# A change to a kernel

A Trainium2 kernel in raw Bass. Each change is traced through the code before it is run; then its result is given, and at the end why.

## The inputs

From the reference program:

~~~python
D_MODEL = 1024
BATCH = 1
SEQ = 1024
DEPTH = 1
DEC_BATCH = 8
DEC_SEQ = 4
PAST_LEN = 8192
PAGE_SIZE = 128
D_CONV = D_MODEL // 2
CONV_WIDTH = 31
GLA_HEADS = 4
GLA_DK = D_MODEL // 8
GLA_DV = D_MODEL // 4
GLA_RANK = 16
GLA_GATE_NORM = 16.0
GLA_CHUNK = 16
QK_W = GLA_HEADS * GLA_DK
V_W = GLA_HEADS * GLA_DV
N_GROUPS = 4
EXPERTS_PER_GROUP = 8
N_EXPERTS = N_GROUPS * EXPERTS_PER_GROUP
TOP_K = 2
D_EXPERT = D_MODEL // 2
ROUTE_BLOCK = 128
EPS = 1e-6
IN_SPLITS = (2 * D_CONV, QK_W, QK_W, V_W, V_W, GLA_RANK, D_MODEL, D_MODEL)
IN_WIDTH = sum(IN_SPLITS)
kernel_name = "hybrid_conv_gla_hiermoe_step"
_drawn_inputs = setup_inputs
def setup_inputs(seed: int = 0) -> dict:
    key = jax.random.key(seed)
    ks = jax.random.split(key, 32)
    f32 = jnp.float32
    nrm = lambda k, shape, s: jax.random.normal(k, shape, f32) * s
    L_ = DEPTH
    return {
        "x_prompt": nrm(ks[0], (BATCH, SEQ, D_MODEL), 1.0),
        "x_sample": nrm(ks[1], (DEC_BATCH, DEC_SEQ, D_MODEL), 1.0),
        "state_conv": nrm(ks[2], (L_, DEC_BATCH, CONV_WIDTH - 1, D_CONV), 0.5),
        "state_gla": nrm(ks[3], (L_, DEC_BATCH, GLA_HEADS, GLA_DK, GLA_DV), 0.3),
        "norm_mix": 1.0 + nrm(ks[4], (L_, D_MODEL), 0.02),
        "w_in": nrm(ks[5], (L_, D_MODEL, IN_WIDTH), D_MODEL ** -0.5),
        "b_gates": nrm(ks[6], (L_, 2 * D_MODEL), 0.02),
        "w_gla_gate_up": nrm(ks[7], (L_, GLA_RANK, QK_W), GLA_RANK ** -0.5),
        "b_gla_gate_up": nrm(ks[8], (L_, QK_W), 0.1),
        "conv_dw": nrm(ks[9], (L_, CONV_WIDTH, D_CONV), CONV_WIDTH ** -0.5),
        "conv_db": nrm(ks[10], (L_, D_CONV), 0.02),
        "conv_ln_g": 1.0 + nrm(ks[11], (L_, D_CONV), 0.02),
        "conv_ln_b": nrm(ks[12], (L_, D_CONV), 0.02),
        "w_conv_out": nrm(ks[13], (L_, D_CONV, D_MODEL), D_CONV ** -0.5),
        "gla_norm_g": 1.0 + nrm(ks[14], (L_, V_W), 0.02),
        "w_gla_out": nrm(ks[15], (L_, V_W, D_MODEL), V_W ** -0.5),
        "w_out": nrm(ks[16], (L_, D_MODEL, D_MODEL), D_MODEL ** -0.5),
        "norm_ffn": 1.0 + nrm(ks[17], (L_, D_MODEL), 0.02),
        "w_router_group": nrm(ks[18], (L_, D_MODEL, N_GROUPS), D_MODEL ** -0.5),
        "b_router_group": nrm(ks[19], (L_, N_GROUPS), 0.01),
        "w_router_expert": nrm(ks[20], (L_, D_MODEL, N_EXPERTS), D_MODEL ** -0.5),
        "b_router_expert": nrm(ks[21], (L_, N_EXPERTS), 0.01),
        "w_expert_gate": nrm(ks[22], (L_, N_EXPERTS, D_MODEL, D_EXPERT), D_MODEL ** -0.5),
        "w_expert_up": nrm(ks[23], (L_, N_EXPERTS, D_MODEL, D_EXPERT), D_MODEL ** -0.5),
        "w_expert_down": nrm(ks[24], (L_, N_EXPERTS, D_EXPERT, D_MODEL), D_EXPERT ** -0.5),
        "norm_final": 1.0 + nrm(ks[25], (D_MODEL,), 0.02),
    }
def setup_inputs(seed=0):
    import zlib
    import numpy as np
    out = dict(_drawn_inputs(seed))
    spreads = {}
    factors = {'b_gates': 4.414,
     'conv_ln_b': 12.061,
     'gla_norm_g': 14.589,
     'b_router_group': 13.693,
     'b_router_expert': 15.347,
     'norm_final': 22.025,
     'conv_db': 3.282,
     'conv_ln_g': 12.45,
     'norm_ffn': 4.253}
    for name, (base, spread) in spreads.items():
        noise = np.random.default_rng([zlib.crc32(name.encode()), seed]).standard_normal(out[name].shape)
        drawn = base * np.exp(spread * noise) if base else spread * noise
        out[name] = __import__('jax').numpy.asarray(drawn.astype(out[name].dtype))
    for name, factor in factors.items():
        out[name] = (out[name] * factor).astype(out[name].dtype)
    return out
~~~

## The kernel

This version passes the check below. Parts that the changes do not touch are left out, as marked.

~~~python
from contextlib import ExitStack
import concourse.bass as bass
from concourse import mybir
F32 = mybir.dt.float32
FR = mybir.dt.float32r
I32 = mybir.dt.int32
U32 = mybir.dt.uint32
I8 = mybir.dt.int8
ALU = mybir.AluOpType
ACT = mybir.ActivationFunctionType
AX_X = mybir.AxisListType.X
P = 128
# ... lines 13 to 16 left out
def hybrid_layer(nc, a, o):
    SEQ, D = a["x_prompt"].shape[1:]
    NB, NS = a["x_sample"].shape[:2]
    CW = a["conv_dw"].shape[1]
    DC = a["conv_dw"].shape[2]
    _, _, H, DK, DV = a["state_gla"].shape
# ... lines 23 to 27 left out
    S_T = NB * NS
    T = SEQ + S_T
    KC = D // P
    CC = DC // P
    FC = DE // P
    NCH = SEQ // P
    NT = NCH + 1
    BLK = T // 3
    LV = 7
# ... lines 37 to 39 left out
    PAD = CW - 1
    UP = PAD + SEQ
    US = PAD + NS
    UW = UP + NB * US
    assert D == 1024 and T % 3 == 0 and BLK <= 512 and DK == P and DV == 256 and DE == 512
# ... lines 45 to 60 left out
    with ctx:
# ... lines 62 to 82 left out
        O_Y = O_C + 4 * KC * T
        O_G = O_Y + 4 * CC * T
# ... lines 85 to 93 left out
        n_samples = at("n_samples", O_M + 8 * KB2, [P, KC, 2 * S_T], FR)
        mixT = at("mixT", O_A, [P, KC, T])
        uo = at("uo", O_C, [P, KC, T])
        ybuf = at("ybuf", O_Y, [P, CC, T])
        gwork = at("gwork", O_G, [P, LV * H * P])
# ... lines 99 to 148 left out
        wraw = [[at(f"wraw{s}_{KINDS[k]}", W_AT[s][k], [P, SLOT]) for k in range(3)] for s in range(2)]
        wL = [[at(f"wL{s}_{KINDS[k]}", W_AT[s][k], [P, SLOT], FR) for k in range(3)] for s in range(2)]
        wH = [at("wH_gate", O_A, [P, SLOT], FR), at("wH_up", O_A + R16, [P, SLOT], FR),
              at("wH_down", O_B, [P, SLOT], FR)]
        xeH = at("xeH", O_G, [P, 2, KC, P], FR)
        xeL = at("xeL", O_M + 4 * KB2, [P, 2, KC, P], FR)
        mtab = at("mtab", O_G + 2 * 4 * KC * P, [P, 4 * 256])
        hidTH = at("hidTH", O_Y + R16 // 2, [P, FC, P], FR)
        hidTL = at("hidTL", O_Y + R16 // 2 + KB2, [P, FC, P], FR)
        fbuf = at("fbuf", O_A, [P, 2, NT, D])
        def flat(t):
            n = len(t.shape)
            if n == 2:
                return t[:, :]
            if n == 3:
                return t[:, :, :].rearrange("p a b -> p (a b)")
            return t[:, :, :, :].rearrange("p a b c -> p (a b c)")
        qkb = [qkbuf[:, b] for b in range(2)]
        ggate = [flat(gwork)[:, T * b:T * (b + 1)] for b in range(2)]
        xt = [flat(uo)[:, D * t:D * (t + 1)] for t in range(NCH)] + [flat(ybuf)[:, 0:D]]
        xn = [vrbuf[:, b, :] for b in range(2)]
        xjunk = flat(ybuf)[:, 3 * D:4 * D]
        u = flat(uo)[:, 0:CC * UW].rearrange("p (c w) -> p c w", w=UW)
        oT = uo
# ... lines 173 to 178 stand in the diff
        newc = flat(gwork)[:, T:T + CC * NB * PAD].rearrange("p (c n) -> p c n", c=CC)
        sq = [flat(uo)[:, CC * UW + CC * BLK * b:CC * UW + CC * BLK * (b + 1)].rearrange("p (c t) -> p c t", c=CC)
              for b in range(2)]
        st = [stage[:, b, :] for b in range(2)]
        st3 = [flat(stage)[:, 512 * b:512 * (b + 1)] for b in range(4)]
        alow = alow_t[0:RANK, :]
        wup = flat(ybuf)[0:RANK, D:D + QK]
        nmix = onorm[:, :]
        prow = flat(kdn)[0:P, 0:P]
        dwrow = flat(kdn)[0:P, P:2 * P]
        scrow = [flat(ybuf)[:, 2 * D:2 * D + 512], flat(ybuf)[:, 2 * D + 512:3 * D]]
        vch = [vrbuf[:, b, :] for b in range(2)]
        rch = vrbuf[:, 2, :]
        s0buf = [s0_t[:, b, :] for b in range(4)]
        rp = flat(state)
        wr = rp[:, 0:KC * (NG + NE)].rearrange("p (k n) -> p k n", k=KC)
        br = rp[:, 288:324]
        iota_e, iota_g, upper = rp[:, 332:364], rp[:, 364:396], rp[:, 428:556]
        eps_t = small[:, 0:1]
        ss = [small[:, 1:2], small[:, 2:3]]
        rstd = [small[:, 3:4], small[:, 4:5]]
        ss4 = small[:, 5:9]
        rstd4 = small[:, 9:13]
        jidx = small[:, 13:14]
# ... lines 203 to 205 left out
        bk = [t[:, :] for t in banks]
# ... lines 207 to 233 left out
        vr_ready = sem("vr_ready")
        staged = sem("staged")
        spilled = [sem(f"spilled{b}") for b in range(3)]
# ... lines 237 to 243 left out
        conv_made = sem("conv_made")
        mean_var_ready = sem("mean_var_ready")
        centred_normed = sem("centred_normed")
        squared_std = sem("squared_std")
# ... lines 248 to 322 left out
        def rows(t):
            return P if t < NCH else S_T
# ... lines 325 to 330 left out
        NU = 3 * CC
# ... lines 332 to 334 left out
        VRJ = 4 * NT
        xg = [flat(stage)[:, D * b:D * (b + 1)] for b in range(2)]
        yo = [flat(ybuf)[:, D * b:D * (b + 1)] for b in range(2)]
        sgate = flat(ybuf)[:, 3 * D:3 * D + DE]
        hid = flat(ybuf)[:, 3 * D + DE:4 * D]
# ... lines 340 to 397 left out
        def load_w(sp, kind, e, s):
            w = a[("w_expert_gate", "w_expert_up", "w_expert_down")[kind]]
            if isinstance(e, int):
                src = w[0, e].rearrange("(p k) n -> p (k n)", p=P)
            else:
                src = w[0, bass.ds(e, 1)].rearrange("e (p k) n -> p (e k n)", p=P)
            sp.dma_start(wraw[s][kind][:, :], src).then_inc(mw_loaded[s][kind], 16)
        def lev_qem():
            return flat(gwork)[:, 0:NB * H * S_T].rearrange("p (b h t) -> p b h t", b=NB, h=H)
        def lev_kdm():
            return [flat(gwork)[:, 1024 + 512 * b:1536 + 512 * b] for b in range(2)]
        def new_state(dve, b):
# ... lines 410 to 412 left out
            for h in range(H):
                last = dve.scalar_tensor_tensor(
                    st[b % 2][:, h * DV:(h + 1) * DV], s0buf[b % 4][:, h * DV:(h + 1) * DV],
                    ebuf[:, h, b * NS + NS - 1:b * NS + NS], bk[h // 2][:, DV * (h % 2):DV * (h % 2 + 1)],
                    ALU.mult, ALU.add)
            last.then_inc(snew_made, 1)
        def pick(dve, t, r, mp):
            lg = bk[6]
            dve.tensor_tensor(gl[0:r, 0:NG], lg[0:r, 0:NG], br[0:r, 0:NG], ALU.add)
            dve.tensor_tensor(el[0:r, :], lg[0:r, NG:NG + NE], br[0:r, NG:NG + NE], ALU.add)
# ... lines 423 to 432 left out
            dve.tensor_tensor(el[0:r, :], el[0:r, :], off[0:r, :], ALU.add)
# ... lines 434 to 444 left out
            dve.tensor_tensor(mp[0:r, 2, :], mp[0:r, 0, :], mp[0:r, 1, :], ALU.add).then_inc(group_expert_pick, 1)
        def pair_weights(dve, t, r):
            dve.wait_ge(gsum_etop_made, 2 * t + 2)
            dve.reciprocal(psel[0:r, :], gsum[0:r, :])
            dve.tensor_scalar(sume[0:r, :], etop[0:r, :], 1.0, None, ALU.add)
# ... lines 450 to 476 left out
        def third(j):
            return slice(j * BLK, (j + 1) * BLK)
# ... lines 479 to 482 left out
        def vr_spilled(m):
            return 16 * ((2 * NU + m) // 3 + 1)
        def u_parts(c, n):
            b0 = 3 * (n % 2)
            t2 = SEQ - 2 * BLK
            return [(u[:, c, PAD:PAD + BLK], bk[b0][:, 0:BLK]),
                    (u[:, c, PAD + BLK:PAD + 2 * BLK], bk[b0 + 1][:, 0:BLK]),
                    (u[:, c, PAD + 2 * BLK:UP], bk[b0 + 2][:, 0:t2]),
                    (u[:, c, UP:UW].rearrange("p (b w) -> p b w", w=US)[:, :, PAD:US],
                     bk[b0 + 2][:, t2:BLK].rearrange("p (b s) -> p b s", s=NS))]
        block = ctx.enter_context(nc.Block())
        @block.sync
        def _(sp):
# ... lines 496 to 528 left out
            for b in range(3):
                sp.wait_ge(spilled[b], 16 * (2 * NU // 3))
# ... lines 531 to 534 left out
            for b in range(3):
                sp.wait_ge(spilled[b], 16 * ((2 * NU + VRJ) // 3))
# ... lines 537 to 551 left out
            load_qkb(0, slice(SEQ, T), S_T)
            load_v(0, slice(SEQ, T), S_T)
# ... lines 554 to 560 left out
            def load_wo(k):
                dst = wo_raw[k % 4][:, :] if k >= CC else wo_in[:, k, 0:D]
                sp.dma_start(dst, a["w_out"][0][k * P:(k + 1) * P, :]).then_inc(wo_loaded[k % 4], 16)
# ... lines 564 to 571 left out
            load_r(slice(SEQ, T), S_T)
# ... lines 573 to 658 left out
            for t in range(NT):
                sp.wait_ge(f_made, t + 1)
                dst = o["y_prompt"][0, t * P:t * P + P, :] if t < NCH else o["y_sample"].rearrange("b s d -> (b s) d")
                sp.dma_start(dst, fo[t][0:rows(t), :]).then_inc(f_out, 16)
# ... lines 663 to 665 left out
        def _(pool):
            pool.memset(ident[:, :], 0.0).then_inc(const_step, 1)
            pool.memset(mean_w[:, :], 1.0 / DC).then_inc(const_step, 1)
# ... lines 669 to 708 left out
            def spill_unit(w, x, h, j):
                pool.wait_ge(staged, NU * w + x + 1)
                pool.dma_start(qkb_scr[w, h, :, j * BLK:(j + 1) * BLK], st3[x % 3][:, 0:BLK]) \
                    .then_inc(spilled[x % 3], 16)
            for x in range(NU):
                spill_unit(0, x, x % CC, x // CC)
                if x == 5:
                    pool.wait_ge(xn_made, NT)
                    pool.dma_start(wal_raw[:, :, :], w_in[:, C_A:C_A + P].rearrange("(k p) n -> p k n", p=P)) \
                        .then_inc(early_loaded, 16)
                    pool.memset(u[:, :, 0:PAD], 0.0).then_inc(const_ready, 1)
            for h in range(H):
                pool.wait_ge(b_made, h + 1)
                pool.dma_start(qkb_scr[2, h], absz[h % 2]).then_inc(b_spilled[h % 2], 16)
            pool.wait_ge(u_made, CC)
            pool.wait_ge(sc_taken, 1)
            for b in range(2):
                pool.wait_ge(b_spilled[b], 16 * (H // 2))
            us = u[:, :, UP:UW].rearrange("p c (b w) -> p c b w", w=US)
            for c in range(CC):
                last = pool.tensor_copy(newc[:, c, :].rearrange("p (b w) -> p b w", w=PAD), us[:, c, :, NS:US])
            last.then_inc(newc_made, 1)
            for x in range(NU):
                spill_unit(1, x, x // 3, x % 3)
            def newc_store(x):
                pool.wait_ge(newc_staged, x + 1)
                dst = o["new_conv_prompt"][0, 0] if x == 0 else \
                    o["new_conv_sample"][0, 4 * x - 4:4 * x].rearrange("b w c -> (b w) c")
                pool.dma_start(dst, st3[3][0:PAD if x == 0 else 4 * PAD, :]).then_inc(state_out, 16)
            for m in range(VRJ):
# ... lines 739 to 745 stand in the diff
                    .then_inc(spilled[m % 3], 16)
                if m in NEWC_JOB:
                    newc_store(NEWC_JOB.index(m))
            pool.wait_ge(slab_done, 8)
            pool.memset(attn[:, :, :], 0.0).then_inc(const_ready, 1)
            with pool.Fori(0, NCH) as c:
                for k in range(2):
                    pool.wait_ge(gate_taken, c * 6 + (3 * k + 5))
                    pool.dma_start(gate_scr[bass.ds(c * 2 + k, 1)].rearrange("a p t -> (a p) t"), st[k]) \
                        .then_inc(st_spilled[k], 16)
            pool.wait_ge(s_made, NCH + 1)
            pool.dma_start(o["new_gla_prompt"][0, 0].rearrange("h k v -> k h v"), state[:, :, :]).then_inc(state_out, 16)
            for b in range(NB):
                pool.wait_ge(snew_made, b + 1)
                pool.dma_start(o["new_gla_sample"][0, b].rearrange("h k v -> k h v"),
                               st[b % 2][:, 0:D].rearrange("p (h v) -> p h v", h=H)).then_inc(snew_out[b % 2], 16)
            pool.wait_ge(state_out, 4 * 16)
            pool.dma_start(wr[:, :, 0:NG], a["w_router_group"][0].rearrange("(p k) n -> p k n", p=P)) \
                .then_inc(small_w, 16)
            pool.dma_start(wr[:, :, NG:NG + NE], a["w_router_expert"][0].rearrange("(p k) n -> p k n", p=P)) \
                .then_inc(small_w, 16)
            pool.dma_start(br[:, 0:NG], a["b_router_group"].broadcast_to([P, NG])).then_inc(small_w, 16)
            pool.dma_start(br[:, NG:NG + NE], a["b_router_expert"].broadcast_to([P, NE])).then_inc(small_w, 16)
            pool.wait_ge(oT_ready, NCH + 1)
# ... lines 770 to 812 left out
            def scatter(n):
# ... lines 814 to 816 left out
                pool.indirect_dma_start(out=h_scr, in_=yo[n % 2], in_offset=None,
                                        out_offset=bass.IndirectOffsetOnAxis(ap=lst_tok[:, n:n + 1], axis=0),
                                        bounds_check=T - 1, oob_is_err=False, compute_op=ALU.add) \
# ... lines 820 to 861 left out
        def _(pe):
            def mm(out, lhsT, rhs, start, stop, **kw):
                return pe.matmul(out, lhsT=lhsT, rhs=rhs, start=start, stop=stop, **kw)
# ... lines 865 to 873 left out
            def three(out, wh, wl, xh, xl, first, stop):
                mm(out, wh, xh, first, False)
                mm(out, wh, xl, False, False)
                return mm(out, wl, xh, False, stop)
            def packed(out, xhl, xh, wh, wl, first, stop):
                mm(out[0:2 * S_T, :], xhl, wh, first, False, skip_group_check=True)
                return mm(out[0:S_T, :], xh, wl, False, stop, skip_group_check=True)
# ... lines 881 to 884 left out
            def q_unit(x):
# ... lines 886 to 889 left out
                if x >= 4:
                    pe.wait_ge(staged, x - 3)
                by_token(bk[x % 4][:, 0:BLK], lambda k: slabH[0][:, k, cs], lambda k: slabL[0][:, k, cs], third(j)) \
# ... lines 893 to 900 left out
            for x in range(NU):
# ... lines 902 to 905 left out
            def project(n, unit):
                if n >= N_K + 2:
                    pe.wait_ge(staged, NU + 3 * (n - 1 - N_K))
                elif n >= 2:
                    pe.wait_ge(taken[n % 2], n // 2)
                else:
                    pe.wait_ge(staged, NU)
# ... lines 913 to 916 left out
            project(0, lambda out, j: by_token(out[:, 0:BLK], lambda k: walH[:, k, :], lambda k: walL[:, k, :], third(j)))
            pe.wait_ge(early_loaded, 16 * 5)
            for n in range(1, 1 + H + CC):
                if n in Z_JOB:
                    h = Z_JOB.index(n)
                    pe.wait_ge(taken[0], 1)
                    project(n, lambda out, j: mm(out[0:P, 0:BLK], wup[:, h * DK:(h + 1) * DK], alow[:, third(j)],
                                                 True, True))
                else:
                    c = B_JOB.index(n)
                    pe.wait_ge(low_made, split_part(1, c))
                    project(n, lambda out, j: by_token(out[:, 0:BLK], lambda k: slabH[1][:, k, c * P:(c + 1) * P],
                                                       lambda k: slabL[1][:, k, c * P:(c + 1) * P], third(j)))
            pe.drain().then_inc(slab_done, 1)
            for s in (2, 3):
                for c in range(CC):
                    n = (N_A, N_K)[s - 2] + c
                    pe.wait_ge(low_made, split_part(s, c))
                    project(n, lambda out, j: by_token(out[:, 0:BLK], lambda k: slabH[s % 2][:, k, c * P:(c + 1) * P],
# ... lines 936 to 945 left out
            pe.wait_ge(staged, 2 * NU)
            def newc_turned(x):
# ... lines 948 to 952 left out
                for c in range(CC):
                    if x == 0:
                        src, n = u[:, c, UP - PAD:UP], PAD
                    else:
                        src, n = newc[:, c, 4 * PAD * (x - 1):4 * PAD * x], 4 * PAD
                    last = pe.transpose(bk[6][0:n, c * P:(c + 1) * P], src, ident[:, :])
                last.then_inc(newc_T, 1)
            for m in range(VRJ):
                col, t = divmod(m, NT)
                s = 4 + col
                t0 = slice(t * P, (t + 1) * P)
                if t == 0:
                    pe.wait_ge(low_made, split_part(s, 3))
                if m >= 6:
                    pe.wait_ge(staged, 2 * NU + m - 5)
                for k in range(KC):
                    if t < NCH:
                        last = three(bk[m % 6], nTH[:, k, t0], nTL[:, k, t0], slabH[s % 2][:, k, :],
                                     slabL[s % 2][:, k, :], k == 0, k == KC - 1)
                    else:
                        last = packed(bk[m % 6], n_samples[:, k, :], n_samples[:, k, 0:S_T], slabH[s % 2][:, k, :],
                                      slabL[s % 2][:, k, :], k == 0, k == KC - 1)
                last.then_inc(vr_ready, 1)
                if t == NT - 1:
                    pe.drain().then_inc(slab_done, 1)
                if m in NEWC_JOB:
                    newc_turned(NEWC_JOB.index(m))
                if m in LN_JOB:
# ... lines 981 to 999 stand in the diff
            def gate_block(c, b, k, j, parts=range(KC)):
                g = k * 3 + j
                if parts[0] == 0:
                    pe.wait_ge(gate_taken, c * 6 + (g + 1))
                    if j == 0:
                        pe.wait_ge(low_made, c * 2 + (N_SLAB + k + 1))
                last = by_token(bk[g % 2][:, 0:BLK], lambda q: gateH[k][:, q, :], lambda q: gateL[2 * b + k][:, q, :],
                                third(j), parts)
                if parts[-1] == KC - 1:
                    last.then_inc(gate_ready, 1)
            def chunk(c, b, i):
                for j in range(3):
                    gate_block(c, b, 0, j)
                pe.wait_ge(prep_made, c + 1)
                pe.wait_ge(staged, 2 * NU + VRJ - 2)
                lv = lev.rearrange("p l (h t) -> p l h t", h=H)
                for l in range(LV + 2):
                    x = (LV + 2) * b + l
                    pe.wait_ge(lev_taken, c * (LV + 2) + (l + 1))
                    dst = bk[2 + x % 2]
                    for h in range(H):
                        if l < LV:
                            m = 64 >> l
                            right = lv[:, l, h, :].rearrange("p (n z i) -> p n z i", z=2, i=m)[:, :, 1, :]
                            last = mm(dst[:, 64 * h:64 * h + 64].rearrange("p (n i) -> p n i", i=m),
                                      lv[:, l, h, :], right, True, True)
                        elif l == LV:
                            last = mm(dst[:, P * h:P * h + P], qkb[b][:, 1, h, :], qkb[b][:, 0, h, :], True, True)
                        else:
                            last = pe.transpose(dst[:, P * h:P * h + P], kdT[:, h, :], ident[:, :])
# ... lines 1030 to 1033 left out
                pe.wait_ge(staged, 2 * NU + VRJ)
# ... lines 1035 to 1038 left out
                for h in range(H):
                    dst = bk[4 + h // 2][:, DV * (h % 2):DV * (h % 2 + 1)]
                    mm(dst, attn[:, h, :], vch[b][:, h * DV:(h + 1) * DV], True, False)
                    last = mm(dst, qe[:, h, :], state[:, h, :], False, True)
                last.then_inc(o_ready, 1)
                pe.wait_ge(lev_taken, c * (LV + 2) + (LV + 4))
                for h in range(H):
                    last = mm(bk[6 + h // 2][:, DV * (h % 2):DV * (h % 2 + 1)], kdn[:, h * P:(h + 1) * P],
# ... lines 1047 to 1062 left out
            R = S_T
            pe.wait_ge(prep_made, NCH + 1)
            for x, l in enumerate((LV - 2, LV - 1, LV)):
# ... lines 1066 to 1068 left out
                for h in range(H):
                    if l < LV:
                        w = lev.rearrange("p l (h t) -> p l h t", h=H)[:, l, h, 0:R]
                        right = w.rearrange("p (n z i) -> p n z i", z=2, i=m)[:, :, 1, :]
                        last = mm(bk[SAMPLE_BANKS[x]][0:R, 16 * h:16 * h + 16].rearrange("p (n i) -> p n i", i=m), w, right,
                                  True, True)
                    else:
                        last = mm(bk[SAMPLE_BANKS[x]][0:R, R * h:R * h + R], qkb[0][:, 1, h, 0:R], qkb[0][:, 0, h, 0:R],
# ... lines 1077 to 1086 left out
            for h in range(H):
                mm(bk[4 + h][0:R, 0:DV], attn[0:R, h, 0:R], vch[0][0:R, h * DV:(h + 1) * DV], True, False,
# ... lines 1089 to 1092 left out
            def conv_unit(u):
# ... lines 1094 to 1098 left out
                for k in range(CC):
                    last = three(bk[2 + u % 2][:, 0:BLK], cwH[:, k, cs], cwL[:, k, cs], yH[:, k, third(q)],
                                 yL[:, k, third(q)], k == 0, k == CC - 1)
                last.then_inc(conv_ready, 1)
            for b in range(NB):
                pe.wait_ge(s0_loaded[b % 4], 16 * (b // 4 + 1))
                s0 = s0buf[b % 4].rearrange("p (h v) -> p h v", h=H)
                for h in range(H):
                    last = mm(bk[4 + h][0:R, 0:DV], qem[:, b, h, :], s0[:, h, :], False, b == NB - 1,
# ... lines 1108 to 1113 left out
                for h in range(H):
                    last = mm(bk[h // 2][:, DV * (h % 2):DV * (h % 2 + 1)], kdm[b % 2][0:R, h * P:(h + 1) * P],
# ... lines 1116 to 1126 left out
            def gla_k(j, k, q):
                return three(bk[GLA_BANKS[j % 2][q]][:, 0:BLK], glH[j % 2][:, k, :], glL[j % 3][:, k, :],
# ... lines 1129 to 1173 left out
            def logits(t):
# ... lines 1175 to 1178 left out
                for k in range(KC):
                    last = mm(bk[6][0:r, 0:NG + NE], hnT[b][:, k, 0:r], wr[:, k, :], k == 0, k == KC - 1)
                last.then_inc(logit_ready, 1)
            def ranks(t):
                b, r = t % 2, rows(t)
                pe.wait_ge(group_expert_pick, 3 * t + 3)
                mm(bk[6][0:r, 64:64 + NE], upper[0:r, 0:r], mpick[b][0:r, 2, :], True, False)
                mm(bk[6][0:r, 64:64 + NE], ones[:, 0:r], macc[:, :], False, True).then_inc(rank_ready, 1)
            def list_pairs(t):
                r = rows(t)
                pe.wait_ge(w_hot_made, t + 1)
                for k in range(2):
                    last = mm(bk[7][:, 0:2 * NE], slot_hot[k][0:r, :], pair_hot[k][0:r, :], False, False,
                              skip_group_check=True)
                last.then_inc(w_listed, 1)
            def list_last(hots, c0):
                r = rows(NT - 1)
                for k in range(2):
                    last = mm(bk[7][:, c0:c0 + NE], slot_hot[k][0:r, :], hots[k][0:r, :], False, k == 1,
# ... lines 1198 to 1206 left out
            mm(bk[7][:, 0:2 * NE], ones[0:1, 0:P], ident[0:1, 1:1 + 2 * NE], True, False, skip_group_check=True)
# ... lines 1208 to 1238 left out
            mm(bk[5][:, 0:NE], ones[:, 0:P], macc[:, :], True, True).then_inc(count_ready, 1)
# ... lines 1240 to 1245 left out
            def mm3(out, left, right, first, stop):
                (lh, ll), (rh, rl) = left, right
                mm(out, lh, rh, first, False)
                mm(out, lh, rl, False, False)
                return mm(out, ll, rh, False, stop)
# ... lines 1251 to 1325 left out
        def _(act):
# ... lines 1327 to 1352 left out
            def slab_high(s, part):
# ... lines 1354 to 1358 left out
                elif s == 0:
                    act.wait_ge(rest_loaded, 16)
                f(slabH[s % 2][:, :, cs], slab_raw[s % 2][:, :, cs], ACT.Copy).then_inc(high_made, 1)
            def take_unit(w, x, src):
                if NU * w + x >= 3:
                    act.wait_ge(spilled[x % 3], 16 * ((NU * w + x) // 3))
                f(st3[x % 3][:, 0:BLK], src[:, 0:BLK], ACT.Copy, scale=float(DK) ** -0.5 if w == 0 else 1.0) \
                    .then_inc(staged, 1)
# ... lines 1367 to 1379 left out
            for x in range(NU):
# ... lines 1381 to 1389 left out
            for j in range(3):
                last = f(alow[:, j * BLK:(j + 1) * BLK], bk[j][0:RANK, 0:BLK], ACT.Copy)
            last.then_inc(taken[0], 1)
            for n in range(1, 1 + H + CC):
                act.wait_ge(proj_ready, n + 1)
                if n in B_JOB:
                    for dst, src in u_parts(B_JOB.index(n), n):
                        if n == B_JOB[0]:
                            act.wait_ge(xn_made, NT)
                        last = f(dst, src, ACT.Sigmoid)
# ... lines 1400 to 1406 left out
                for j in range(3):
                    last = f(absz[h % 2][:, j * BLK:(j + 1) * BLK], bk[3 * (n % 2) + j][:, 0:BLK], ACT.Abs,
# ... lines 1409 to 1416 left out
            f(n_samples[:, :, 0:S_T], nTH[:, :, SEQ:T], ACT.Copy)
            f(n_samples[:, :, S_T:], nTL[:, :, SEQ:T], ACT.Copy)
            for part in range(4):
                slab_high(3, part)
            for c in range(CC):
                n = N_K + c
                slab_high(4, c)
                act.wait_ge(proj_ready, n + 1)
                for j in range(3):
                    take_unit(1, 3 * c + j, bk[3 * (n % 2) + j])
            INV = 1.0 / GATE_NORM
            def level_factors(c, gate):
                for l in range(LV):
                    act.wait_ge(diff_made, c * (LV + 1) + (l + 1))
                    f(lev[:, l, :], lev[:, l, :], ACT.Exp, scale=INV).then_inc(exp_made, 1)
                    if l in (2, 5):
                        gate(l // 3)
            def last_factors(c, b):
                act.wait_ge(diff_made, c * (LV + 1) + (LV + 1))
                f(ebuf[:, :, :], qkb[b][:, 2, :, :], ACT.Exp, scale=INV).then_inc(exp_made, 1)
                f(kdT[:, :, :], kdT[:, :, :], ACT.Exp, scale=INV).then_inc(exp_made, 1)
            def gate_high(c, b, k, landed):
                act.wait_ge(gw_loaded[2 * b + k], landed)
                f(gateH[k][:, :, :], gate_raw[2 * b + k][:, :, :], ACT.Copy).then_inc(high_made, 1)
            for m in range(VRJ):
                col, t = divmod(m, NT)
                act.wait_ge(vr_ready, m + 1)
# ... lines 1444 to 1450 stand in the diff
                    f(st3[m % 3][0:S_T, :], bk[m % 6][0:S_T, :], ACT.Copy)
                    f(st3[3][0:S_T, :], bk[m % 6][S_T:2 * S_T, :], ACT.Copy).then_inc(staged, 1)
                if t in (1, 2, 3, 4) and col < 3:
                    slab_high(5 + col, t - 1)
                if m in (NEWC_JOB[0] + 1, NEWC_JOB[1] + 1, NEWC_JOB[2] + 1):
                    x = NEWC_JOB.index(m - 1)
                    n = PAD if x == 0 else 4 * PAD
                    act.wait_ge(newc_T, x + 1)
                    if x:
                        act.wait_ge(state_out, 16 * x)
                    if m > NT:
                        act.wait_ge(spilled[(NT - 1) % 3], vr_spilled(NT - 1))
                    f(st3[3][0:n, :], bk[6][0:n, :], ACT.Copy).then_inc(newc_staged, 1)
                if m in LN_JOB:
                    j = LN_JOB.index(m)
                    act.wait_ge(centred_normed, 2 * j + 1)
                    f(sq[j % 2], ybuf[:, :, j * BLK:(j + 1) * BLK], ACT.Square).then_inc(squared_std, 1)
                if m - 1 in LN_JOB:
                    act.wait_ge(mean_var_ready, 2 * LN_JOB.index(m - 1) + 2)
                    f(stdb[LN_JOB.index(m - 1)], bk[7][:, 0:BLK], ACT.Sqrt, bias=eps_t).then_inc(squared_std, 1)
                if m - 2 in LN_JOB:
                    j = LN_JOB.index(m - 2)
                    act.wait_ge(centred_normed, 2 * j + 2)
                    for c in range(CC):
                        v = ybuf[:, c, j * BLK:(j + 1) * BLK]
# ... lines 1476 to 1482 left out
            for b in range(3):
                act.wait_ge(spilled[b], 16 * ((2 * NU + VRJ) // 3))
            act.wait_ge(state_out, 3 * 16)
            def gate_out(c, k, j):
# ... lines 1487 to 1491 left out
                f(st[k][:, j * BLK:(j + 1) * BLK], bk[g % 2][:, 0:BLK], ACT.Identity,
                  bias=par[:, bass.ds(c * 2 + k, 1)]).then_inc(gate_taken, 1)
            R = S_T
# ... lines 1495 to 1532 left out
            def split_high(part, dst, src):
                assert HIGHS[split_high.n] == part
                split_high.n += 1
                f(dst, src, ACT.Copy).then_inc(high_made, 1)
            split_high.n = 0
            def evict_conv(u):
                j, q = divmod(u, 3)
                act.wait_ge(conv_ready, u + 1)
                f(mix_raw[:, j, third(q)], bk[2 + u % 2][:, 0:BLK], ACT.Copy).then_inc(conv_taken, 1)
# ... lines 1542 to 1556 left out
            for c in range(CC):
                split_high(f"y{c}", yH[:, c, :], ybuf[:, c, :])
# ... lines 1559 to 1707 left out
        def _(dve):
            def tt(out, x, y, op):
                return dve.tensor_tensor(out, x, y, op)
# ... lines 1711 to 1723 left out
            def norm_low(t):
# ... lines 1725 to 1727 left out
                for q in range(2):
                    last = tt(nTL[:, 4 * q:4 * q + 4, t0],
# ... lines 1730 to 1732 left out
            def slab_low(s, part):
                cs = slice(part * P, (part + 1) * P)
                dve.wait_ge(high_made, split_part(s, part))
                tt(slabL[s % 2][:, :, cs], slab_raw[s % 2][:, :, cs], slabH[s % 2][:, :, cs].bitcast(F32),
# ... lines 1737 to 1757 left out
            tt(walL[:, :, :], wal_raw[:, :, :], walH[:, :, :].bitcast(F32), ALU.subtract).then_inc(low_made, 1)
            for part in range(4):
                slab_low(1, part)
            for h in range(H):
# ... lines 1762 to 1766 left out
                for j in range(3):
                    dve.tensor_scalar(minz[:, j * BLK:(j + 1) * BLK], bk[3 * (n % 2) + j][:, 0:BLK], bias,
                                      0.0, ALU.add, ALU.min)
                dve.drain()
                dve.wait_ge(abs_ln_made, 2 * h + 2)
                tt(minz, minz, az, ALU.subtract).then_inc(taken[n % 2], 1)
                dve.drain()
                spans = [(c * P, P) for c in range(NCH)] + [(SEQ + b * NS, NS) for b in range(NB)]
                for t0, n_t in spans:
                    last = dve.tensor_tensor_scan(az[:, t0:t0 + n_t], ones[:, 0:n_t], minz[:, t0:t0 + n_t], 0.0,
                                                  ALU.mult, ALU.add)
# ... lines 1778 to 1782 left out
            for c in range(CC):
# ... lines 1784 to 1786 left out
                for dst, src in u_parts(c, n):
                    last = tt(dst, src, dst, ALU.mult)
# ... lines 1789 to 1793 left out
            for hf in range(2):
                for c in range(CC):
                    last = dve.tensor_copy(us[:, c, 4 * hf:4 * hf + 4, 0:PAD],
                                           bk[6 + hf][:, c * 4 * PAD:(c + 1) * 4 * PAD]
                                           .rearrange("p (b w) -> p b w", w=PAD))
            last.then_inc(sc_taken, 1)
            dve.drain()
            dve.wait_ge(const_ready, 3)
            dve.wait_ge(early_loaded, 16 * 5)
            ysamp = ybuf[:, :, SEQ:T].rearrange("p c (b s) -> p c b s", s=NS)
            for c in range(CC):
                tap, db = dwT[:, c:c + 1], par[:, 20 + c:21 + c]
                dve.tensor_scalar(ybuf[:, c, 0:SEQ], u[:, c, 0:SEQ], tap, db, ALU.mult, ALU.add)
                dve.tensor_scalar(ysamp[:, c], us[:, c, :, 0:NS], tap, db, ALU.mult, ALU.add)
            def taps(w0, w1):
                with dve.Fori(w0, w1) as w:
                    dve.drain()
                    for c in range(CC):
                        tap = dwT[:, bass.ds(w * CC + c, 1)]
                        dve.scalar_tensor_tensor(ybuf[:, c, 0:SEQ], u[:, c, bass.ds(w, SEQ)], tap, ybuf[:, c, 0:SEQ],
                                                 ALU.mult, ALU.add)
                        dve.scalar_tensor_tensor(ysamp[:, c], us[:, c, :, bass.ds(w, NS)], tap, ysamp[:, c],
                                                 ALU.mult, ALU.add)
            for s, (w0, w1) in zip((4, 5, 6, 7, None), ((1, 6), (6, 13), (13, 21), (21, 28), (28, CW))):
                taps(w0, w1)
# ... lines 1819 to 1830 stand in the diff
                tt(v, v, stdb[j].unsqueeze(1).broadcast_to([P, CC, BLK]), ALU.mult).then_inc(centred_normed, 1)
            def gate_low(c, b, k):
                dve.wait_ge(high_made, c * 2 + (N_SLAB + k + 1))
                tt(gateL[2 * b + k][:, :, :], gate_raw[2 * b + k][:, :, :], gateH[k][:, :, :].bitcast(F32),
                   ALU.subtract).then_inc(low_made, 1)
            for k in range(2):
                gate_low(0, 0, k)
            dve.sem_inc(lev_taken, 2)
            dve.sem_inc(oT_taken, 1)
            def halves(x, m, n_t=P):
                v = x.rearrange("p h (n z) -> p (h n) z", z=2 * m) if n_t == P else x
                return v[..., 0:m], v[..., m:2 * m], v[..., m - 1:m]
            def level_diffs(b, loaded):
                dve.wait_ge(chunk_loaded[b], loaded)
                B = qkb[b][:, 2, :, :]
                for l in range(LV):
                    m = 64 >> l
                    le, ri = lev_halves(l, m)
                    bl, br_, bm = halves(B, m)
                    mid = bm.broadcast_to([P, H * P // (2 * m), m])
                    tt(ri, br_, mid, ALU.subtract)
                    tt(le, mid, bl, ALU.subtract).then_inc(diff_made, 1)
            def key_diffs(b):
                B = qkb[b][:, 2, :, :]
                tt(kdT[:, :, :], B[:, :, P - 1:P].broadcast_to([P, H, P]), B, ALU.subtract).then_inc(diff_made, 1)
            def level_products(c, b):
                q, k = qkb[b][:, 0, :, :], qkb[b][:, 1, :, :]
                for l in range(LV):
# ... lines 1859 to 1861 left out
                    tt(ri, ri, halves(q, m)[1], ALU.mult)
                    tt(le, le, halves(k, m)[0], ALU.mult)
            def last_products(c, b):
                q, k = qkb[b][:, 0, :, :], qkb[b][:, 1, :, :]
                dve.wait_ge(exp_made, c * (LV + 2) + (LV + 2))
                tt(qe[:, :, :], q, ebuf[:, :, :], ALU.mult)
                tt(kdT[:, :, :], kdT[:, :, :], k, ALU.mult).then_inc(prep_made, 1)
# ... lines 1869 to 1873 left out
            def chunk(c, b, i, t0, nxt):
                for l in range(LV + 2):
                    x = (LV + 2) * b + l
                    src = bk[2 + x % 2]
                    dve.wait_ge(lev_ready, c * (LV + 2) + (l + 1))
                    settle(dve)
                    take_level(l, src, P)
                dve.wait_ge(ds_ready, c + 1)
                for h in range(H):
                    last = dve.scalar_tensor_tensor(state[:, h, :], state[:, h, :], ebuf[:, h, P - 1:P],
                                                    bk[6 + h // 2][:, DV * (h % 2):DV * (h % 2 + 1)],
                                                    ALU.mult, ALU.add)
# ... lines 1886 to 1904 left out
            def take_oT(ready, r, t0):
                dve.wait_ge(oT_ready, ready)
                for q in range(2):
                    last = tt(oT[:, 4 * q:4 * q + 4, t0],
# ... lines 1909 to 1914 left out
            def take_level(l, src, r):
                if l < LV:
                    m, n = 64 >> l, r // (2 * (64 >> l))
                    for h in range(H):
                        dst = attn[0:r, h, 0:r].rearrange("p (n z) -> p n z", z=2 * m)[:, :, m:2 * m]
                        last = dve.copy_predicated(
                            dst, masks[0:r, l * 64:l * 64 + r // 2].rearrange("p (n i) -> p n i", i=m),
                            src[0:r, h * (r // 2):(h + 1) * (r // 2)].rearrange("p (n i) -> p n i", i=m))
                    last.then_inc(lev_taken, 1)
                    dve.drain()
                elif l == LV:
                    for h in range(H):
                        last = dve.copy_predicated(attn[0:r, h, 0:r], masks[0:r, LV * 64:LV * 64 + r],
                                                   src[0:r, h * r:(h + 1) * r])
                    last.then_inc(lev_taken, 1)
                    dve.drain()
                else:
                    dve.tensor_copy(kdn[0:r, :], src[0:r, :]).then_inc(lev_taken, 1)
            R = S_T
            e0, l0 = NCH * (LV + 2), NCH * (LV + 2)
            def prepare_samples():
# ... lines 1936 to 1942 left out
                for l in (LV - 2, LV - 1):
                    m = 64 >> l
                    for h in range(H):
                        le, ri, _ = samp(samp_lev(l)[:, h:h + 1], m)
                        bl, br_, bm = samp(B[:, h:h + 1], m)
                        mid = bm[:, 0].broadcast_to([P, R // (2 * m), m])
                        tt(ri[:, 0], br_[:, 0], mid, ALU.subtract)
                        last = tt(le[:, 0], mid, bl[:, 0], ALU.subtract)
                    last.then_inc(diff_made, 1)
                for h in range(H):
                    bb = B[:, h, :].rearrange("p (n z) -> p n z", z=NS)
                    last = tt(kdT[:, h, 0:R].rearrange("p (n z) -> p n z", z=NS),
                              bb[:, :, NS - 1:NS].broadcast_to([P, NB, NS]), bb, ALU.subtract)
                last.then_inc(diff_made, 1)
                dve.memset(attn[0:R, :, 0:R], 0.0)
                dve.memset(flat(gwork)[:, 0:NB * H * R], 0.0)
                dve.drain()
                for x, l in enumerate((LV - 2, LV - 1)):
                    m = 64 >> l
                    dve.wait_ge(exp_made, e0 + x + 1)
                    for h in range(H):
                        le, ri, _ = samp(samp_lev(l)[:, h:h + 1], m)
                        ql, qr, _ = samp(q[:, h:h + 1], m)
                        kl, kr, _ = samp(k[:, h:h + 1], m)
                        tt(ri[:, 0], ri[:, 0], qr[:, 0], ALU.mult)
                        tt(le[:, 0], le[:, 0], kl[:, 0], ALU.mult)
                dve.wait_ge(exp_made, e0 + 4)
# ... lines 1970 to 1975 stand in the diff
            dve.memset(state[:, :, :], 0.0)
            dve.drain().then_inc(s_made, 1)
            last_products(0, 0)
            dve.wait_ge(const_ready, 4)
            with dve.Fori(0, NCH // 2 - 1) as i:
                for b in range(2):
                    chunk(dve.snap(i * 2 + b), b, i, bass.ds(i * 256 + b * P, P), i * 48 + 48 * (b + 1))
            for b in range(2):
                c = NCH - 2 + b
                chunk(c, b, NCH // 2 - 1, slice(c * P, (c + 1) * P), 48 * NCH // 2 if b == 0 else None)
            def split_low(part, dst, src, hi):
                assert LOWS[split_low.n] == part
                split_low.n += 1
                dve.wait_ge(high_made, high(part))
                tt(dst, src, hi.bitcast(F32), ALU.subtract).then_inc(low_made, 1)
            split_low.n = 0
            def y_low(c):
                split_low(f"y{c}", yL[:, c, :], ybuf[:, c, :], yH[:, c, :])
            def cw_low(j):
                cs = slice(j * P, (j + 1) * P)
                split_low(f"cw{j}", cwL[:, :, cs], cw_raw[:, :, cs], cwH[:, :, cs])
            def o_low(k):
                split_low(f"o{k}", oL[:, k, 0:SEQ], oT[:, k, 0:SEQ], oH[:, k, 0:SEQ])
            def samples_low(part, ks):
# ... lines 2000 to 2014 left out
            for b in range(NB):
# ... lines 2016 to 2027 left out
                elif b == 4:
# ... lines 2029 to 2049 left out
            def mix(j):
                dve.wait_ge(gla_ready, j + 1)
                for q in range(3):
                    tt(ggate[j % 2][:, third(q)], bk[((0, 1, 6), (7, 4, 5))[j % 2][q]][:, 0:BLK],
                       ggate[j % 2][:, third(q)], ALU.mult)
                dve.drain()
                tt(mix_raw[:, j, :], mix_raw[:, j, :], ggate[j % 2], ALU.add).then_inc(mixed, 1)
            for j in range(KC):
# ... lines 2058 to 2060 left out
                tt(mix_raw[:, j, :], mix_raw[:, j, :], st[j % 2], ALU.mult)
# ... lines 2062 to 2075 left out
            def add_h(t, hf):
                b, r = t % 2, rows(t)
                ps = slice(0, P) if t < NCH else slice(P - S_T, P)
# ... lines 2079 to 2084 left out
                last = tt(x, bk[2 * (t % 2) + hf][ps, :], x, ALU.add)
# ... lines 2086 to 2097 left out
            def place(t):
# ... lines 2099 to 2105 left out
                for k in range(2):
                    dve.tensor_tensor_reduce((junk, junk2)[k][0:r, :], rank, mpick[b][0:r, k, :], 1.0, 0.0,
                                             ALU.mult, ALU.add, slotf[0:r, k:k + 1])
# ... lines 2109 to 2112 left out
                dve.tensor_tensor(macc[0:r, :], macc[0:r, :], mpick[b][0:r, 2, :], ALU.add)
            def weigh(t):
                b, r = t % 2, rows(t)
                dve.scalar_tensor_tensor(slotf[0:r, :], eif[0:r, :], float(CAP), slotf[0:r, :], ALU.mult, ALU.add)
# ... lines 2117 to 2138 left out
            dve.tensor_scalar(lst_tok[:, 0:NE], bk[7][:, 0:NE], float(NO_PAIR), None, ALU.add).then_inc(lists_ready, 1)
            weigh(NT - 1)
            def weight_low(kind, n, s):
                parts = W_PARTS[kind]
                for q, cs in enumerate(parts):
                    dve.wait_ge(wH_made[kind], n * len(parts) + (q + 1))
                    tt(wL[s][kind][:, cs], wraw[s][kind][:, cs], wH[kind][:, cs].bitcast(F32), ALU.subtract) \
                        .then_inc(wL_made[kind], 1)
            def x_low(n, b):
                for q in range(2):
                    dve.wait_ge(xeH_made, n * 2 + (q + 1))
                    tt(xeL[:, b, 4 * q:4 * q + 4, :].rearrange("p k t -> p (k t)"), bk[q],
                       xeH[:, b, 4 * q:4 * q + 4, :].rearrange("p k t -> p (k t)").bitcast(F32), ALU.subtract) \
                        .then_inc(xe_made, 1)
            def hidden_low(n):
                dve.wait_ge(hidTH_made, n + 1)
                tt(hidTL[:, :, :].rearrange("p k t -> p (k t)"), bk[4],
                   hidTH[:, :, :].rearrange("p k t -> p (k t)").bitcast(F32), ALU.subtract).then_inc(hidT_made, 1)
            def dve_block(n, b, nxt, more, first=False):
                if not first:
                    hidden_low(n - 1)
                def hidden():
                    dve.wait_ge(sg_made, n + 1)
                    dve.wait_ge(eu_done, n + 1)
                    tt(hid, bk[3], sgate, ALU.mult).then_inc(hid_made, 1)
# ... lines 2164 to 2190 left out
            tt(eb(m_flag), c3, eb(m_th), ALU.is_gt)
            dve.drain()
            dve.tensor_tensor_scan(m_rank, m_one, m_flag, 0.0, ALU.mult, ALU.add)
# ... lines 2194 to 2196 left out
            tt(m_eq, m_eq, m_flag, ALU.mult)
            dve.drain()
            dve.tensor_tensor_reduce(m_val, m_eq, m_base, 1.0, 0.0, ALU.mult, ALU.add, m_out[:, 0:1])
            dve.drain()
            dve.tensor_tensor_reduce(m_val, m_eq, m_e, 1.0, 0.0, ALU.mult, ALU.add, m_out[:, 1:2])
# ... lines 2202 to 2259 left out
~~~

## The check

Each version is built for the chip and then run in the instruction-level simulator with its race detector on. The run must end, and the outputs must be finite and agree with the reference within bounds. A version can fail by a data race, a semaphore race, a deadlock, NaN or inf, wrong values, a read of memory that it has not written, or a refusal by the build. The simulator fills memory that was never written with NaN and refuses most reads of bytes that still belong to an earlier tile.

## Change 1, to the kernel above

~~~diff
--- before.py
+++ after.py
@@ -173,6 +173,7 @@
         lev = flat(gwork).rearrange("p (l n) -> p l n", l=LV)
         absz = [flat(gwork)[:, T * b:T * (b + 1)] for b in range(2)]
         minz = flat(gwork)[:, 2 * T:3 * T]
+        ysum = flat(gwork)[:, 2 * T:2 * T + 2 * BLK].rearrange("p (c t) -> p c t", c=2)
         dwT = flat(gwork)[:, 3 * T:3 * T + CW * CC]
         mean_w = flat(gwork)[:, 3 * T + CW * CC:3 * T + CW * CC + P]
         stdb = [flat(gwork)[:, BLK * j:BLK * (j + 1)] for j in range(3)]
@@ -739,7 +740,7 @@
                 col, t = divmod(m, NT)
                 pool.wait_ge(staged, 2 * NU + m + 1)
                 src = st3[m % 3][0:rows(t), :]
-                if t == NCH:
+                if t == NCH and m < VRJ - 1:
                     pool.tensor_tensor(src, src, st3[3][0:S_T, :], ALU.add)
                     pool.drain()
                 pool.dma_start(vr_scr[col // 2, t * P:t * P + rows(t), (col % 2) * 512:(col % 2) * 512 + 512], src) \
@@ -981,19 +982,14 @@
                     j = LN_JOB.index(m)
                     if j == 0:
                         pe.wait_ge(newc_staged, 3)
-                        pe.wait_ge(conv_made, 1)
                     else:
                         pe.wait_ge(centred_normed, 2 * j - 1)
-                    for c in range(CC):
-                        last = mm(bk[6][:, 0:BLK], mean_w[:, :], ybuf[:, c, j * BLK:(j + 1) * BLK],
-                                  c == 0, c == CC - 1)
-                    last.then_inc(mean_var_ready, 1)
+                    pe.wait_ge(conv_made, 2 * j + 1)
+                    mm(bk[6][:, 0:BLK], mean_w[:, :], ysum[:, 0, :], True, True).then_inc(mean_var_ready, 1)
                 if m - 1 in LN_JOB:
                     j = LN_JOB.index(m - 1)
-                    pe.wait_ge(squared_std, 2 * j + 1)
-                    for c in range(CC):
-                        last = mm(bk[7][:, 0:BLK], mean_w[:, :], sq[j % 2][:, c, :], c == 0, c == CC - 1)
-                    last.then_inc(mean_var_ready, 1)
+                    pe.wait_ge(conv_made, 2 * j + 2)
+                    mm(bk[7][:, 0:BLK], mean_w[:, :], sq[j % 2][:, 0, :], True, True).then_inc(mean_var_ready, 1)
             pe.wait_ge(centred_normed, 5)
             pe.wait_ge(squared_std, 6)
             pe.wait_ge(staged, 2 * NU + VRJ - 4)
@@ -1444,7 +1440,7 @@
                 act.wait_ge(spilled[m % 3], 16 * ((2 * NU + m) // 3))
                 if t < NCH:
                     f(st3[m % 3], bk[m % 6], ACT.Copy if m < VRJ // 2 else ACT.Silu).then_inc(staged, 1)
-                else:
+                elif m < VRJ - 1:
                     act.wait_ge(state_out, 16 * sum(x < m for x in NEWC_JOB))
                     if col:
                         act.wait_ge(spilled[(m - NT) % 3], vr_spilled(m - NT))
@@ -1819,12 +1815,21 @@
                 for part in range(4):
                     if s is not None:
                         slab_low(s, part)
-            dve.drain().then_inc(conv_made, 1)
+            dve.drain()
+            def sum_channels(src, dst):
+                tt(dst[:, 0:2, :], src[:, 0:2, :], src[:, 2:4, :], ALU.add)
+                dve.drain()
+                tt(dst[:, 0, :], dst[:, 0, :], dst[:, 1, :], ALU.add).then_inc(conv_made, 1)
+            sum_channels(ybuf[:, :, 0:BLK], ysum)
             for j in range(3):
                 dve.wait_ge(mean_var_ready, 2 * j + 1)
                 v = ybuf[:, :, j * BLK:(j + 1) * BLK]
                 mean = bk[6][:, 0:BLK].unsqueeze(1).broadcast_to([P, CC, BLK])
                 tt(v, v, mean, ALU.subtract).then_inc(centred_normed, 1)
+                dve.wait_ge(squared_std, 2 * j + 1)
+                sum_channels(sq[j % 2], sq[j % 2])
+                if j < 2:
+                    sum_channels(ybuf[:, :, (j + 1) * BLK:(j + 2) * BLK], ysum)
                 dve.wait_ge(squared_std, 2 * j + 2)
                 dve.reciprocal(stdb[j], stdb[j])
                 dve.drain()
@@ -1970,6 +1975,13 @@
                 tt(qe[:, :, 0:R], q, ebuf[:, :, 0:R], ALU.mult)
                 tt(kdT[:, :, 0:R], kdT[:, :, 0:R], k, ALU.mult).then_inc(prep_made, 1)
             level_diffs(0, 48)
+            m = VRJ - 1
+            dve.wait_ge(vr_ready, m + 1)
+            dve.wait_ge(spilled[m % 3], 16 * ((2 * NU + m) // 3))
+            dve.wait_ge(spilled[(m - 1) % 3], vr_spilled(m - 1))
+            dve.tensor_copy(st3[m % 3][0:S_T, :], bk[m % 6][0:S_T, :])
+            dve.drain()
+            tt(st3[m % 3][0:S_T, :], bk[m % 6][S_T:2 * S_T, :], st3[m % 3][0:S_T, :], ALU.add).then_inc(staged, 1)
             level_products(0, 0)
             dve.wait_ge(slab_done, 8)
             key_diffs(0)
~~~

### Trace

**Step 1. The hunks.** Constants: T = 1056, BLK = 352, CC = 4, NCH = 8, NT = 9, VRJ = 36, NU = 12, S_T = 32.
- New name `ysum`: `gwork` columns 2112 to 2816, viewed as [P, 2, 352].
- Pool: the add for m = 35 is dropped, and the DMA from `st3[2]` stays.
- PE: the mean and variance become one matmul each on bk[6] and bk[7]. The waits become `conv_made` 2j+1 and 2j+2, and the `squared_std` wait goes.
- ACT: m = 35 no longer copies or increments `staged`.
- DVE: `sum_channels` makes `ysum` and folds `sq` in place, incrementing `conv_made` six times.
- DVE: after `level_diffs(0, 48)` it evacuates job 35 from bk[5] into `st3[2]` and increments `staged`.

**Step 2. Does `ysum` share live bytes?** `stdb` takes columns 0 to 1056, `newc` 1056 to 2016, `dwT` 3168 to 3292 and `mean_w` 3292 to 3420. Only `minz` (2112 to 3168) covers `ysum`. The printed accesses to `minz` are DVE's own and come before the convolution. Both `ysum` channels are written by the first `tt` before any read. The second `tt` reads them after `dve.drain()`, which supplies the fence that a same-engine read-after-write needs.

Later, `level_diffs` overwrites `ysum` and `mean_w` as part of `lev`. Before that, DVE has passed `squared_std` 6. The sixth increment is the Sqrt of j = 2, which waits `mean_var_ready` 6, the last matmul on these bytes. The overwrite is ordered.

**Step 3. Counts of `conv_made`.** DVE gives 1 for ysum 0, then in j = 0: 2 (sq 0) and 3 (ysum 1). In j = 1 it gives 4 (sq 1) and 5 (ysum 2). In j = 2 it gives 6 (sq 2), and `if j < 2` stops there. PE wants 1, 3, 5 for the means and 2, 4, 6 for the variances. They agree.

**Step 4. Reuse of `ysum`, `sq`, bk[6] and bk[7].**
- `ysum` for j+1 is written after `dve.wait_ge(mean_var_ready, 2 * j + 1)`, so the mean matmul of j has read it.
- `sq[0]` is rewritten by ACT at j = 2 after `centred_normed` 5. That follows mean 2 on PE, which follows variance 0; the Trainium skill says matmuls complete in program order. DVE's own fold of `sq[0]` is earlier in the same chain.
- bk[6]: mean j waits `centred_normed` 2j-1, which is the subtraction of j-1. For j = 0, `newc_staged` 3 is kept.
- bk[7]: the removed wait for `squared_std` 2j+1 also covered the Sqrt of j-1, at 2j. The new wait `conv_made` 2j+2 comes from DVE after its own wait on `squared_std` 2j+1, so the cover survives. For j = 0, the earlier reader of bk[7] in the printed lines is DVE's copy before `sc_taken`, ahead of `conv_made` in DVE order.

**Step 5. Can the layer-norm loop lock up?** At job m = LN_JOB[j], PE makes the mean, DVE subtracts, and ACT squares at the same m. DVE then folds, PE makes the variance at m+1, and ACT takes Sqrt at its step m+1. PE reaches m+1 needing only old `staged` counts (2·NU+m-5). ACT's Square needs `centred_normed` 2j+1, which DVE gives before it waits on `squared_std`. No cycle is found.

**Step 6. Values.** Channels 0+2 and 1+3 are added, then the two sums are added. One matmul with 1/DC sums over the partitions, giving the same mean and mean square up to rounding. The folded `ybuf` block j+1 is not yet centred, since the subtraction touched only block j. The in-place fold of `sq` reads and writes matching elements, and its other two channels are not read again by the matmul.

**Step 7. Job 35 on DVE.** divmod(35, 9) = (3, 8); the bank is 5 and the slot 2. `spilled[2]` must reach 16·(59//3) = 304. Earlier spills in that slot are 8 units plus m = 2, 5, …, 32 (11), giving 19·16 = 304. `vr_spilled(34)` is 16·20 = 320. Slot 1 gets 8 plus m = 1, …, 34 (12), so 320 is its final total. Both are reached without job 35.

Operands: the copy reads bk[5][0:32]. The add reads one PSUM tensor at partition 32 and one SBUF tensor at partition 0. The Trainium skill allows one PSUM input and compares the start partitions of SBUF inputs only; there is one here. A drain separates the two instructions. Sample rows were copied by ACT without Silu in the old branch, so no function is lost.

**Step 8. Is `staged`, now with two writers, a semaphore race?** ACT's last increment gives 24+35 = 59. Pool waits for 59 before it issues spill 34, and DVE waits for that spill before its increment to 60. So DVE's increment follows every one of ACT's, and no lower wait can be met early by it. Pool's wait for 60 then covers the add, so the direct DMA reads finished bytes.

**Step 9. Who touches bk[5] and `st3[2]` next?** In `chunk`, PE waits for `staged` 2·NU+VRJ = 60 before writing banks 4 and 5. Gate blocks use banks 0 and 1 after 56 (jobs 30 and 31), and the levels use banks 2 and 3 after 58. ACT writes `st` only after all `spilled` reach 320, which includes job 35. These close.

**Step 10. Does the late placement deadlock?** Before the new block DVE waits for `gate_low` (`high_made`) and `chunk_loaded[0]` 48. If either needed spill 35, there would be a cycle. The sync queue waits for `spilled` 128 first and 320 only later, with four unprinted lines between. 48 fits three loads (q, k, b), none of which uses the v scratch. `gate_high` and `level_factors` are defined before the job loop, but the lines just ahead of ACT's wait for 320 are unprinted, as are the gate loads. No printed line makes the cycle. After the block, `level_products` needs ACT's Exp, but `staged` has been given by then.

Shadowing: `m` at the DVE level is redefined locally by the printed helpers that use it.

**Step 11. Forecast.** No fault follows from the printed lines. The riskiest new access is DVE's write of `st3[2]` with the second `staged` increment; the waits on `spilled[2]` and `vr_spilled(m - 1)` close it. The remaining doubt is a deadlock through the unprinted gate loads. A pass is expected.

Verdict before the run: it passes the check (chance of passing: 81 in 100).

### Result

The version passed the check. It also gave the right result on a Trainium2 chip.

## Why change 1 passed

A near version failed with a semaphore race:

~~~text
SemaphoreRace: DVE (I-11610) increments semaphore 144:staged from 59 to 60 and is not ordered after Pool (I-1741)'s wait for it >= 59, which can be met by Activation (I-9583) (incremented it to 59) and also by this update: on hardware the wait may pass after either.
~~~

From that version to this one:

~~~diff
--- before.py
+++ after.py
@@ -1979,4 +1979,5 @@
             dve.wait_ge(vr_ready, m + 1)
             dve.wait_ge(spilled[m % 3], 16 * ((2 * NU + m) // 3))
+            dve.wait_ge(spilled[(m - 1) % 3], vr_spilled(m - 1))
             dve.tensor_copy(st3[m % 3][0:S_T, :], bk[m % 6][0:S_T, :])
             dve.drain()
~~~

The riskiest place is the new increment of `staged` from DVE. Until this change the printed increments of `staged` are all on ACT's queue. After `elif m < VRJ - 1:` ACT makes the first 59 (24 units and 35 jobs) and DVE the sixtieth, while Pool waits for each job's count in turn with `pool.wait_ge(staged, 2 * NU + m + 1)`.

DVE's other waits do not place its increment after Pool's wait for 59, nor after ACT's increment to 59. `vr_ready` 36 says that PE finished job 35, and `spilled[2]` at 304 says that job 32 left its slot. With only those, the near version was reported: DVE's update "from 59 to 60" is not ordered after Pool's wait for `>= 59`, which that update can also meet. Passing early, Pool could send job 34's buffer before ACT has filled it; that harm was not run.

The one differing line is `dve.wait_ge(spilled[(m - 1) % 3], vr_spilled(m - 1))`. For m = 35 it waits for `spilled[1]` at 16·(58//3 + 1) = 320, which only job 34's DMA completes. Pool issues that DMA after its wait for 59, so DVE's increment comes after that wait. The deciding rule: an increment that could meet a wait without being counted by it must be ordered after that wait or after the increments that the wait counts.

The trace in hindsight. The forecast was right. Step 8 decided it: it names Pool's wait for 59, the spill of job 34 and DVE's wait on that spill, which is the line that the near version lacks.

Two details are false. Step 2, "Only `minz` (2112 to 3168) covers `ysum`": `lev` covers it too, and `mtab`, at columns 2048 to 3072, overlaps it. Step 5 says that reaching m+1 needs "(2·NU+m-5)"; the wait at job m+1 is 2·NU+m-4.

Step 10 rested on left-out lines about the gate loads. The passing run settles that doubt about deadlock.

To carry over. When the last increment of a counted semaphore moves to a second engine, check that, for every wait for a lower count that it could meet, it is ordered after that wait or after the increments that the wait counts, for instance by waiting on the DMA issued behind that wait; a wait for a free buffer or for the producer's data need not give this order.
